# A change to a kernel

A Trainium2 kernel in Tile. Each change is traced through the code before it is run; then its result is given, and at the end why.

## The inputs

From the reference program:

~~~python
D_MODEL = 1024
BATCH = 1
SEQ = 256
DEPTH = 1
NSA_HEADS = 8
NSA_GROUPS = 2
NSA_HPG = NSA_HEADS // NSA_GROUPS
HEAD_DIM = 64
NSA_DIM = NSA_HEADS * HEAD_DIM
NSA_KV_DIM = NSA_GROUPS * HEAD_DIM
CMP_BLOCK = 32
CMP_STRIDE = 16
CMP_HIDDEN = 256
SEL_BLOCK = 64
SEL_TOPN = 16
WINDOW = 512
Q_BLOCK = 128
SEL_Q_BLOCK = 32
FORCE_BONUS = 1.0e4
ATTN_SCALE = HEAD_DIM ** -0.5
RWKV_HEADS = 8
RWKV_HEAD_DIM = 64
RWKV_DIM = RWKV_HEADS * RWKV_HEAD_DIM
LORA_W = 64
LORA_A = 64
LORA_G = 128
RWKV_GN_EPS = 64e-5
N_BUCKETS = 32
MAX_DISTANCE = 128
PEER_HEADS = 8
N_KEYS = 128
N_EXPERTS = N_KEYS * N_KEYS
PEER_KEY_DIM = 128
PEER_HALF = PEER_KEY_DIM // 2
PEER_TOPK = 16
PEER_TOKEN_BLOCK = 128
ALPHA = (2.0 * DEPTH) ** 0.25
BETA = (8.0 * DEPTH) ** -0.25
LN_EPS = 1e-5
NEG = -1e30
RWKV_COLS = 3 * RWKV_DIM + LORA_W + LORA_A + LORA_G
IN_SIZES = (NSA_DIM,) + (NSA_KV_DIM,) * 6 + (3 * NSA_HEADS, RWKV_COLS, 2 * D_MODEL)
D_IN = int(sum(IN_SIZES))
~~~

The reference program's inputs, by name, type and shape:

~~~text
x: float32 [1, 256, 1024]
ln_in_g: float32 [1024]
ln_in_b: float32 [1024]
rel_bias: float32 [32, 8]
w_in: float32 [1, 1024, 5144]
token_mu: float32 [1, 1792]
cmp_pos: float32 [1, 2, 32, 64]
cmp_w1: float32 [1, 2, 2048, 256]
cmp_b1: float32 [1, 2, 256]
cmp_w2: float32 [1, 2, 256, 64]
cmp_b2: float32 [1, 2, 64]
rwkv_w0: float32 [1, 512]
rwkv_w2: float32 [1, 64, 512]
rwkv_a0: float32 [1, 512]
rwkv_a2: float32 [1, 64, 512]
rwkv_g2: float32 [1, 128, 512]
rwkv_k_k: float32 [1, 512]
rwkv_k_a: float32 [1, 512]
rwkv_r_k: float32 [1, 8, 64]
rwkv_lnx_g: float32 [1, 512]
rwkv_lnx_b: float32 [1, 512]
w_o_nsa: float32 [1, 512, 1024]
w_o_rwkv: float32 [1, 512, 1024]
w_out: float32 [1, 1024, 1024]
ln_mix_g: float32 [1, 1024]
ln_mix_b: float32 [1, 1024]
peer_w_query: float32 [1, 1024, 1024]
peer_sub_keys: float32 [1, 8, 2, 128, 64]
peer_u: float32 [1, 16384, 1024]
peer_v: float32 [1, 16384, 1024]
ln_ffn_g: float32 [1, 1024]
ln_ffn_b: float32 [1, 1024]
~~~

## The kernel

This version passes the check below. Parts that the changes do not touch are left out, as marked.

~~~python
import math
from contextlib import ExitStack
import numpy as np
import concourse.bass as bass
import concourse.tile as tile
from concourse import mybir
from concourse._compat import with_exitstack
F32 = mybir.dt.float32
F32R = mybir.dt.float32r
I32 = mybir.dt.int32
U32 = mybir.dt.uint32
AF = mybir.ActivationFunctionType
OP = mybir.AluOpType
AX = mybir.AxisListType
S, D, P = 256, 1024, 128
NT = S // P
KD = D // P
NP = 4
D_IN = 5144
ALPHA = 2.0 ** 0.25
LN_EPS = 1e-5
GN_EPS = 64e-5
NEG = -1e30
DEC = -math.exp(-0.5)
GC0 = 0.044715
GC1 = math.sqrt(2.0 / math.pi)
LEVELS = 7
NG, NT2 = 7, 4
SIDE0, SIDE1 = 24, 2
C_LO, C_G, C_K, C_R, C_V, C_KC, C_VC, C_Q, C_KS, C_KW, C_MG = 0, 1, 2, 6, 10, 14, 15, 16, 20, 21, 22
N_CH = 38
PRM = ["w0", "a0", "k_k", "k_a", "lnx_g", "lnx_b", "r_k"]
CA = [("ident", 128), ("prm", 44), ("lnT", 32)]
CBK = [("bones", 128), ("lora", 512), ("g2", 512), ("lvl", LEVELS * 128), ("scan1", NP * 129)]
CCK = [("flip", 128), ("cm31", 1), ("gsel", 8), ("pos", 32), ("cw2", 256), ("rbd", 32), ("CB", 256)]
CD = [("sk", 1024), ("iota", 16)]
PACKS = [("ca", CA), ("cb", CBK), ("cc", CCK), ("cd", CD)]
def _tables():
    c = {}
    c["ident"] = np.eye(P, dtype=np.float32)
    c["flip"] = c["ident"][::-1]
    c["bones"] = np.kron(np.eye(2), np.ones((64, 64))).astype(np.float32)
    i = np.arange(P)
    lv = np.zeros((P, LEVELS, P), np.float32)
    for l in range(LEVELS):
        b = i >> l
        lv[:, l, :] = ((b[:, None] >> 1) == (b[None, :] >> 1)) & (b[:, None] == b[None, :] + 1)
    c["lvl"] = lv.reshape(P, -1)
    s1 = np.ones((P, NP, 129), np.float32)
    s1[:, :, 0] = 0.0
    c["scan1"] = s1.reshape(P, -1)
    c["cm31"] = (i >= 31).astype(np.float32)[:, None]
    c["gsel"] = (i[:, None] // 16 == np.arange(8)[None, :]).astype(np.float32)
    c["iota"] = np.tile(np.arange(16, dtype=np.float32), (P, 1))
    return c
def _buckets(d):
    d = np.maximum(d, 0)
    large = 16 + (np.log(np.maximum(d, 1).astype(np.float32) / np.float32(16))
                  / np.float32(math.log(128 / 16)) * np.float32(16)).astype(np.int32)
    return np.where(d < 16, d, np.minimum(large, 31))
def layout(inp):
    a = {k: np.asarray(v) for k, v in inp.items()}
    f = np.ascontiguousarray
    o = {}
# ... lines 65 to 80 left out
    cb = np.concatenate([np.arange(896, 1024), np.arange(1152, 1280)])
# ... lines 82 to 102 left out
    rbd = np.zeros((4, 32, 4, 8), np.float32)
# ... lines 104 to 114 left out
                          a["ln_ffn_g"][0], a["ln_ffn_b"][0]], 0))
    s_, t_ = np.arange(P)[:, None], np.arange(P)[None, :]
    am = np.stack([s_ < t_, s_ <= t_], 1)
    o["amask"] = f(am.astype(np.int32))
    u = np.arange(512)
    d = 384 - u - 1
    oh = (np.arange(32)[:, None] == _buckets(d)[None, :]) & (d >= 0)[None, :]
    o["oh1"] = oh.astype(np.float32)
    o["neg1"] = np.tile(np.where(d >= 0, 0.0, NEG).astype(np.float32), (8, 1))
    n = np.arange(16)
# ... lines 125 to 127 left out
    oc = (np.arange(32)[:, None, None] == _buckets(dd)[None]) & ok[None]
    o["oh2"] = f(oc.astype(np.float32).reshape(32, NT, P, 4, 4).transpose(4, 0, 1, 3, 2).reshape(P, NT, 4, P))
    ng = np.where(ok, 0.0, NEG).astype(np.float32).reshape(NT, P, 1, 16).transpose(1, 0, 2, 3)
    c["CB"] = np.broadcast_to(ng, (P, NT, 8, 16)).reshape(P, 256)
    for name, items in PACKS:
        o[name] = f(np.concatenate([c[k] for k, _ in items], 1))
    return o
@with_exitstack
def body(ctx: ExitStack, tc: tile.TileContext, I: dict, out: bass.AP, dbg=None, mark=lambda n: None):
    nc = tc.nc
    V, A, G, T, SY = nc.vector, nc.scalar, nc.gpsimd, nc.tensor, nc.sync
    cp = ctx.enter_context(tc.tile_pool(name="const", bufs=1))
    sb = ctx.enter_context(tc.tile_pool(name="sb", bufs=1))
    bk = ctx.enter_context(tc.tile_pool(name="blk", bufs=1))
    ps = ctx.enter_context(tc.tile_pool(name="psum", bufs=1, space=bass.MemoryType.PSUM))
    dr = ctx.enter_context(tc.tile_pool(name="dram", bufs=1, space=bass.MemoryType.DRAM))
    PSB = {"A": 2, "B": 3, "C": 2, "D": 1}
    def psum(shape, name, tag="C"):
        return ps.tile(shape, F32, name=name, tag=tag, bufs=PSB[tag])
    def gblk(shape, name, dt=F32):
        return bk.tile(shape, dt, name=name, tag="g", bufs=NG)
    def tmp(shape, name, bufs=2):
        return sb.tile(shape, F32, name=name, tag="t_" + name, bufs=bufs)
    def bcast(ap, shape):
        return ap.to_broadcast(shape)
    def t2(shape, name, dt=F32):
        return sb.tile(shape, dt, name=name, tag="t2", bufs=NT2)
    def rt(shape, name):
        return sb.tile(shape, F32, name=name, tag="r_" + name)
    xs = []
    for ti in range(NT):
        x = sb.tile([P, D], F32, name="x", tag="t4", bufs=2)
        (SY, A)[ti].dma_start(x, I["x"][ti * P:(ti + 1) * P, :])
        xs.append(x)
    cs = {}
    def load_pack(name):
        items = dict(PACKS)[name]
        t = cp.tile([P, sum(n for _, n in items)], F32, name=name)
        SY.dma_start(t, I[name])
        off = 0
        for n, w in items:
            cs[n] = t[:, off:off + w]
            off += w
    load_pack("ca")
    ident = cs["ident"]
    prm = cs["prm"]
    mu = prm[:, 0:14]
    pr = {n: prm[:, 14 + 4 * i:18 + 4 * i] for i, n in enumerate(PRM)}
    b2k = prm[:, 42:43]
    lnT = cs["lnT"].rearrange("p (a k) -> p a k", a=4)
    def ln_params(i):
        t = gblk([P, 2, D], "lnp")
        SY.dma_start(t, bass.AP(tensor=I["ln"].tensor, offset=I["ln"].offset + 2 * i * D,
                                ap=[[0, P], [D, 2], [1, D]]))
        return t
# ... lines 183 to 185 left out
        V.tensor_scalar(x, v, eps, None, op0=OP.add)
        oi = o.bitcast(I32)
        V.tensor_scalar(oi, x.bitcast(I32), 1, None, op0=OP.logical_shift_right)
        V.tensor_scalar(oi, oi, -1.0, float(0x5F3759DF), op0=OP.mult, op1=OP.add)
        for _ in range(3):
# ... lines 191 to 197 left out
    def ln_stats(xin, mv):
        st = tmp([P, 2, 6], "lnst")
        xv = xin.rearrange("p (c f) -> p c f", c=2)
        for c in range(2):
            V.bn_stats(st[:, c, :], xv[:, c, :])
        V.bn_aggr(mv, st)
    def layer_norm(xin, o):
        mv = tmp([P, 2], "lnmv")
        ln_stats(xin, mv)
        rs = tmp([P, 1], "lnrs")
        rsqrt_small(rs, mv[:, 1:2], LN_EPS)
        V.tensor_scalar(o, xin, mv[:, 0:1], rs, op0=OP.subtract, op1=OP.mult)
    def copy(i, o, s):
        A.activation(o, s, AF.Copy)
    def transpose_to(dst, src, n, name, tag="C"):
        for k0 in range(0, n, 4):
            m = min(4, n - k0)
            p = psum([P, 4, P], name, tag)
            for k in range(m):
                T.transpose(p[:, k, :], src(k0 + k), ident)
            copy(k0 // 4, dst[:, k0:k0 + m, :], p[:, :m, :])
    def ln_transpose(xn, dst, li):
        for k0 in range(0, KD, 4):
            p = psum([P, 4, P], "pt")
            for k in range(4):
                T.transpose(p[:, k, :], xn[:, (k0 + k) * P:(k0 + k + 1) * P], ident)
            for k in range(4):
                A.activation(dst[:, k0 + k, :], p[:, k, :], AF.Identity, scale=lnT[:, li, k0 + k:k0 + k + 1],
                             bias=lnT[:, li + 1, k0 + k:k0 + k + 1])
    mark('ln_in')
    hs = []
    hd_ = dr.tile([NT, P, D], F32, name="hd")
# ... lines 230 to 232 left out
    for ti in range(NT):
# ... lines 234 to 236 left out
    for ti in range(NT):
        h = sb.tile([P, D], F32, name=f"h{ti}", tag=f"h{ti}")
        V.tensor_scalar(h, xs[ti], mv0[:, ti, 0:1], rs0[:, ti:ti + 1], op0=OP.subtract, op1=OP.mult)
        hs.append(h)
    for ti in range(NT):
        h32 = sb.tile([P, KD, P], F32, name="h32", tag="t4", bufs=2)
        ln_transpose(hs[ti], h32, 0)
        sl = slice(ti * P, (ti + 1) * P)
# ... lines 245 to 248 left out
    def split(hl, w, eng):
        A.activation(hl[0], w, AF.Copy)
        eng.tensor_tensor(hl[1], w, hl[0].bitcast(F32), op=OP.subtract)
    def proj_chunk(p, w, eng):
        hl = gblk([P, 2, KD, P], "hl", F32R)
        split((hl[:, 0], hl[:, 1]), w, eng)
        for k in range(KD):
            T.matmul(p, hl[:, 0, k, :], hTh[:, k, :], start=k == 0, stop=False)
            T.matmul(p, hl[:, 0, k, :], hTl[:, k, :], start=False, stop=False)
            T.matmul(p, hl[:, 1, k, :], hTh[:, k, :], start=False, stop=k == KD - 1)
    def proj_pair(j, eng):
        wa = gblk([P, 2, KD, P], "wa")
        SY.dma_start(wa, I["wa"][j])
        p = psum([P, 2, S], "pp", "A")
        for c in range(2):
            proj_chunk(p[:, c, :], wa[:, c], eng)
        return p
    mark('proj_rw')
    LOG = sb.tile([P, 2, S], F32, name="LOG", tag="LOG")
    KRV = [[sb.tile([P, 4, P], F32, name=f"{n}{ti}", tag=f"{n}{ti}") for n in ("KT", "RT", "VT")]
           for ti in range(NT)]
    for j in range(7):
        p = proj_pair(j, V)
        if j == 1:
            load_pack("cb")
            bones, lora, g2 = cs["bones"], cs["lora"], cs["g2"]
            amask = cp.tile([P, 2, P], I32, name="amask")
            SY.dma_start(amask, I["amask"])
        if j == 3:
            lnp = ln_params(0)
            for ti in range(NT):
                G.tensor_mul(hs[ti], hs[ti], lnp[:, 0, :])
                G.tensor_add(hs[ti], hs[ti], lnp[:, 1, :])
                SY.dma_start(hd_[ti], hs[ti])
        z = sb.tile([P, 2, S + 1], F32, name="z", tag=f"r_Tm{j % 2}")
        V.memset(z[:, :, 0:1], 0.0)
        A.activation(z[:, :, 1:], p, AF.Copy)
        d = sb.tile([P, 2, S], F32, name="zd", tag=f"r_Mm{j % 2}")
        G.tensor_sub(d, z[:, :, 0:S], z[:, :, 1:])
        for c in range(2):
# ... lines 289 to 291 left out
            else:
                for ti in range(NT):
                    o = KRV[ti][(j - 1) // 2][:, 2 * ((j - 1) % 2) + c, :]
                    V.scalar_tensor_tensor(o, d[:, c, ti * P:(ti + 1) * P], m, z[:, c, 1 + ti * P:1 + (ti + 1) * P],
                                           op0=OP.mult, op1=OP.add)
    if dbg:
        dbg("LOG", LOG)
    ASB = [cp.tile([P, 4, 2, 2, P], F32, name=f"ASB{g}") for g in range(2)]
    for g in range(2):
        G.memset(ASB[g].rearrange("p a b c d -> p (a b c d)"), 0.0)
    hp0 = cp.tile([P, 8], F32, name="hp0")
    V.tensor_scalar(hp0[:, 0:4], pr["w0"], 0.5, None, op0=OP.mult)
    V.tensor_scalar(hp0[:, 4:8], pr["a0"], 0.5, None, op0=OP.mult)
    def c4(ap, n=P):
        return bcast(ap[:, :, None], [P, 4, n])
    def rwkv(ti, st_prev):
        sl = slice(ti * P, (ti + 1) * P)
        K, R, Vt = KRV[ti]
        lo = tmp([P, P], "lo", 1)
        A.activation(lo[0:64], LOG[0:64, 0, sl], AF.Tanh)
        A.activation(lo[64:128], LOG[64:128, 0, sl], AF.Copy)
        pw = psum([P, 4, P], "pw", "B")
        pa = psum([P, 4, P], "pa", "B")
        for c in range(4):
            T.matmul(pw[:, c, :], lora[0:64, c * P:(c + 1) * P], lo[0:64], start=True, stop=True)
            T.matmul(pa[:, c, :], lora[64:128, c * P:(c + 1) * P], lo[64:128], start=True, stop=True)
        ld = rt([P, 4, 129], "ld")
        V.memset(ld[:, :, 0:1], 0.0)
        aa = rt([P, 4, P], "aa")
        for c in range(4):
            A.activation(ld[:, c, 1:], pw[:, c, :], AF.Tanh, bias=hp0[:, c:c + 1], scale=0.5)
            A.activation(aa[:, c, :], pa[:, c, :], AF.Tanh, bias=hp0[:, 4 + c:5 + c], scale=0.5)
        V.tensor_scalar(ld[:, :, 1:], ld[:, :, 1:], 0.5 * DEC, 0.5 * DEC, op0=OP.mult, op1=OP.add)
        V.tensor_scalar(aa, aa, 0.5, 0.5, op0=OP.mult, op1=OP.add)
        L = rt([P, 4, 129], "L")
        V.tensor_tensor_scan(L.rearrange("p a b -> p (a b)"), cs["scan1"], ld.rearrange("p a b -> p (a b)"), 0.0,
                             op0=OP.mult, op1=OP.add)
        Lm = tmp([P, 4, 1], "Lm", 1)
        V.tensor_copy(Lm, L[:, :, 64:65])
        eLm = tmp([P, 4, 1], "eLm", 2)
        A.activation(eLm, Lm, AF.Exp)
        V.tensor_sub(L, L, bcast(Lm, [P, 4, 129]))
        Ep = rt([P, 4, 129], "Ep")
        A.activation(Ep, L, AF.Exp)
        En = ld
        A.activation(En, L, AF.Exp, scale=-1.0)
        kx = rt([P, 4, P], "kx")
        V.tensor_mul(kx, K, c4(pr["k_k"]))
        sq = sb.tile([P, 4, P], F32, name="sq", tag="r_Usb")
# ... lines 341 to 345 left out
        V.reciprocal(sq, sq)
        V.tensor_mul(kx, kx, sq)
        k2 = rt([P, 4, P], "k2")
        V.scalar_tensor_tensor(k2, aa, -1.0, c4(pr["k_a"]), op0=OP.add, op1=OP.mult)
        V.scalar_tensor_tensor(k2, k2, 1.0, K, op0=OP.add, op1=OP.mult)
        AR = sb.tile([P, 4, 2, P], F32, name="AR", tag="ab", bufs=2)
        V.scalar_tensor_tensor(AR[:, :, 0, :], kx, -1.0, Ep[:, :, 0:P], op0=OP.mult, op1=OP.mult)
        V.tensor_mul(AR[:, :, 1, :], R, Ep[:, :, 1:])
        BK = sb.tile([P, 2, 4, P], F32, name="BK", tag="ab", bufs=2)
        V.tensor_mul(aa, kx, aa)
        V.tensor_mul(BK[:, 0], aa, En[:, :, 1:])
        V.tensor_mul(BK[:, 1], k2, En[:, :, 1:])
        V.tensor_mul(k2, k2, R)
        V.tensor_mul(k2, k2, c4(pr["r_k"]))
        pbn = psum([P, 4, P], "pn", "B")
        T.matmul(pbn.rearrange("p a b -> p (a b)"), bones, k2.rearrange("p a b -> p (a b)"), start=True, stop=True)
        bon = L[:, :, 0:P]
        V.tensor_mul(bon, pbn, Vt)
        gs = tmp([P, P], "gs", 1)
        A.activation(gs, LOG[:, 1, sl], AF.Tanh, scale=0.5)
        V.tensor_scalar(gs, gs, 0.5, 0.5, op0=OP.mult, op1=OP.add)
        Vn = sb.tile([P, 4, P], F32, name="Vn", tag="r_aa")
        transpose_to(Vn, lambda c: Vt[:, c, :], 4, "pt", "B")
        if dbg and ti == 0:
            dbg("kk", kx); dbg("Ep", Ep); dbg("AR", AR); dbg("BK", BK); dbg("bon", bon)
        if ti:
            V.tensor_mul(st_prev, st_prev, bcast(eLm, [P, 4, 64]))
        Usb = rt([P, 8, 64], "Usb")
        y = kx
        for g in range(2):
            heads = [(2 * g + i // 2, i % 2) for i in range(4)]
            As = ASB[g]
            for i, (c, b) in enumerate(heads):
                r = slice(64 * b, 64 * b + 64)
                pA = psum([P, 2, 2, P], "pA", "B")
                for q in range(2):
                    T.matmul(pA[:, q].rearrange("p a b -> p (a b)"), BK[r, q, c, :],
                             AR[r, c].rearrange("p a b -> p (a b)"), start=True, stop=True)
                V.copy_predicated(As[:, i], bcast(amask[:, None], [P, 2, 2, P]), pA)
            Tm = rt([P, 4, P], f"Tm{g}")
            Mm = rt([P, 4, P], f"Mm{g}")
            Z = rt([P, 4, P], f"Z{g}")
            idb = bcast(ident[:, None, :], [P, 4, P])
            def lvl(l):
                return bcast(cs["lvl"][:, None, l * P:(l + 1) * P], [P, 4, P])
            pz = psum([P, 4, P], "pz", "B")
            for i in range(4):
# ... lines 393 to 399 left out
            for l in range(1, LEVELS):
# ... lines 401 to 410 left out
                for i in range(4):
                    T.matmul(pm[:, i, :], Z[:, i, :], Mm[:, i, :], start=True, stop=True)
                V.tensor_add(Mm, pm, Mm)
                yield None, None
            W = rt([P, 4, 64], "W")
            for b in range(2):
                pW = psum([P, 2, 64], "pW", "B")
                r = slice(64 * b, 64 * b + 64)
                for q in range(2):
                    c = 2 * g + q
                    T.matmul(pW[:, q, :], As[:, 2 * q + b, 1, 0, :], Vn[:, c, r], start=True, stop=ti == 0)
                    if ti:
                        T.matmul(pW[:, q, :], AR[r, c, 0, :], st_prev[r, c, :], start=False, stop=True)
                copy(g, W[:, b:4:2, :], pW)
            pU = psum([P, 4, 64], "pW", "B")
            for i in range(4):
                T.matmul(pU[:, i, :], Mm[:, i, :], W[:, i, :], start=True, stop=True)
            copy(g + 1, Usb[:, 4 * g:4 * g + 4, :], pU)
            pY = psum([P, 2, P], "pY", "B")
            for i, (c, b) in enumerate(heads):
                r = slice(64 * b, 64 * b + 64)
                T.matmul(pY[r, c - 2 * g, :], Usb[:, 4 * g + i, :], As[:, i, 0, 1, :], start=True, stop=False)
                T.matmul(pY[r, c - 2 * g, :], Vn[:, c, r], As[:, i, 1, 1, :], start=False, stop=ti == 0)
                if ti:
                    T.matmul(pY[r, c - 2 * g, :], st_prev[r, c, :], AR[r, c, 1, :], start=False, stop=True)
            A.activation(y[:, 2 * g:2 * g + 2, :], pY, AF.Copy)
        st = None
        if ti == 0:
            BKn = [sb.tile([P, 4, P], F32, name=f"BKn{q}", tag=f"r_Tm{q}") for q in range(2)]
            for q in range(2):
                transpose_to(BKn[q], lambda c: BK[:, q, c, :], 4, "pt", "B")
            pS = psum([P, 4, 64], "pW", "B")
            for c in range(4):
                for b in range(2):
                    r = slice(64 * b, 64 * b + 64)
                    T.matmul(pS[r, c, :], BKn[0][:, c, r], Usb[:, 2 * c + b, :], start=True, stop=False)
                    T.matmul(pS[r, c, :], BKn[1][:, c, r], Vn[:, c, r], start=False, stop=True)
            st = cp.tile([P, 4, 64], F32, name="state")
            V.tensor_mul(st, pS, bcast(Ep[:, :, 128:129], [P, 4, 64]))
        sq = ld[:, :, 0:P]
        f2 = lambda t: t.rearrange("p a b -> p (a b)")
        pm1 = psum([P, 4, P], "pn", "B")
        T.matmul(f2(pm1), bones, f2(y), start=True, stop=True)
        V.scalar_tensor_tensor(y, pm1, -1.0 / 64, y, op0=OP.mult, op1=OP.add)
        V.tensor_mul(sq, y, y)
        pv1 = psum([P, 4, P], "pn", "B")
        T.matmul(pv1, bones, sq, start=True, stop=True)
# ... lines 458 to 469 left out
        V.tensor_mul(yr, y, pg)
        yield yr, st
    mark('rwkv0')
    for yr0, st in rwkv(0, None):
        pass
    mark('bias')
    load_pack("cc")
    oh1 = t2([32, 512], "oh1")
    SY.dma_start(oh1, I["oh1"])
    rb = cp.tile([32, 8], F32, name="rb")
    SY.dma_start(rb, I["rel_bias"])
    neg1 = t2([8, 512], "neg1")
    SY.dma_start(neg1, I["neg1"])
    oh2 = sb.tile([P, NT, 4, P], F32, name="oh2", tag="t4", bufs=2)
    SY.dma_start(oh2, I["oh2"])
    CB = cs["CB"].rearrange("p (t h n) -> p t h n", t=NT, h=8)
    rbd, pos = cs["rbd"], cs["pos"].rearrange("p (a b) -> p a b", a=2)
    cw2 = cs["cw2"].rearrange("p (a b c) -> p a b c", a=2, b=2)
    cb1 = t2([32, 512], "cb1")
    SY.dma_start(cb1, bass.AP(tensor=I["cb1"].tensor, offset=I["cb1"].offset, ap=[[0, 32], [1, 512]]))
    cb2 = cp.tile([P, 64], F32, name="cb2")
    SY.dma_start(cb2, bass.AP(tensor=I["cb2"].tensor, offset=I["cb2"].offset, ap=[[0, P], [1, 64]]))
    pb = psum([8, 512], "pb")
    T.matmul(pb, rb, oh1, start=True, stop=True)
    ext = t2([8, 512], "ext")
    V.tensor_add(ext, pb, neg1)
    extd = dr.tile([8, 512], F32, name="extd")
    G.dma_start(extd, ext)
    BH = cp.tile([P, 8, 256], F32, name="BH")
    for q in range(4):
        hk = t2([P, 2, 256], "hk")
        G.dma_start(hk, bass.AP(tensor=extd.tensor, offset=extd.offset + 128 + 1024 * q,
                                ap=[[1, P], [512, 2], [1, 256]]))
# ... lines 503 to 505 left out
    for ti in range(NT):
# ... lines 507 to 511 left out
    def plain_pair(j, name, short=False):
        p = proj_pair(j, G)
        t = t2([P, 2, S], name) if short else sb.tile([P, 2, S], F32, name=name, tag=name)
        copy(j, t, p)
        return t
    mark('proj_nsa')
    CC = plain_pair(C_KC // 2, "CC", True)
    QT = [plain_pair(C_Q // 2 + i, f"QT{i}") for i in range(2)]
    KK = plain_pair(C_KS // 2, "KK")
    wb = gblk([P, 2, KD, P], "wb")
    SY.dma_start(wb, I["wb"])
    wbs = [gblk([P, 2, KD, P], f"wb{q}", F32R) for q in range(2)]
    split(wbs, wb, G)
    VN = sb.tile([P, NT, 256], F32, name="VN", tag="VN")
    for ti in range(NT):
        p = psum([P, 2, P], "pp", "A")
        sl = slice(ti * P, (ti + 1) * P)
# ... lines 529 to 537 left out
    GTt = sb.tile([24, S], F32, name="GTt", tag="GTt")
    copy(0, GTt, p[0:24, :])
    load_pack("cd")
    sk = cs["sk"].rearrange("p (a b) -> p a b", a=8)
    mark('cmp')
    cw1 = []
    for i in range(4):
        t = gblk([P, 8, 256], "cw1")
        SY.dma_start(t, I["cw1"][i].rearrange("p (j n) -> p j n", n=256))
        cw1.append(t)
    p1 = psum([32, 512], "pc1")
    for kv in range(2):
        X = t2([P, 16, 2, 16], "X")
        for g in range(2):
            ks = t2([P, 272], "ks")
            V.memset(ks[:, 240:272], 0.0)
            G.dma_start(ks[0:64, 0:256], CC[64 * g:64 * g + 64, kv, :])
            G.dma_start(ks[64:128, 0:255], CC[64 * g:64 * g + 64, kv, 1:256])
            kap = ks[:]
            src = bass.AP(tensor=kap.tensor, offset=kap.offset, ap=[list(kap.ap[0]), [2, 8], [16, 16]])
            V.tensor_add(X[:, 0:8, g, :], src, bcast(pos[:, kv, 0:8, None], [P, 8, 16]))
            src = bass.AP(tensor=kap.tensor, offset=kap.offset + 16, ap=[list(kap.ap[0]), [2, 8], [16, 16]])
            V.tensor_add(X[:, 8:16, g, :], src, bcast(pos[:, kv, 8:16, None], [P, 8, 16]))
        for jj in range(16):
            T.matmul(p1[:, kv * 256:kv * 256 + 256], X[:, jj].rearrange("p g n -> p (g n)"),
                     cw1[2 * kv + jj // 8][:, jj % 8, :], start=jj == 0, stop=jj == 15)
    u = t2([32, 512], "cu")
    V.tensor_add(u, p1, cb1)
    u2 = t2([32, 512], "cu2")
    V.tensor_mul(u2, u, u)
    V.tensor_scalar(u2, u2, GC0, 1.0, op0=OP.mult, op1=OP.add)
    V.tensor_mul(u2, u2, u)
    A.activation(u2, u2, AF.Tanh, scale=GC1)
    V.scalar_tensor_tensor(u, u2, 1.0, u, op0=OP.add, op1=OP.mult)
    pT = psum([P, 4, 32], "pc2")
    for i in range(4):
        T.transpose(pT[:, i, :], u[:, i * P:(i + 1) * P], ident[0:32, 0:32])
    HT = cp.tile([P, 4, 32], F32, name="HT")
    V.tensor_copy(HT, pT)
    pk = psum([P, 32], "pc3")
    w2d = t2([P, 2, 2, 64], "w2d")
    V.tensor_copy(w2d, bcast(cw2[:, 0, :, None, :], [P, 2, 2, 64]))
    for m in range(2):
        T.matmul(pk, w2d[:, m].rearrange("p a b -> p (a b)"), HT[:, m, :], start=m == 0, stop=m == 1)
    kcT = cp.tile([P, 16], F32, name="kcT")
    for g in range(2):
        V.tensor_scalar(kcT[64 * g:64 * g + 64, :], pk[64 * g:64 * g + 64, 16 * g:16 * g + 16], 0.5,
                        b2k[64 * g:64 * g + 64, :], op0=OP.mult, op1=OP.add)
    HV = t2([P, 2, 4, 32], "HV")
    V.tensor_copy(HV, bcast(HT[:, 2:4, None, :], [P, 2, 4, 32]))
    pv = psum([P, 64], "pc4")
    for m in range(2):
        T.matmul(pv, HV[:, m].rearrange("p a b -> p (a b)"), cw2[:, 1, m, :], start=m == 0, stop=m == 1)
    vt = tmp([P, 64], "vt", 1)
    V.scalar_tensor_tensor(vt, pv, 0.5, cb2, op0=OP.mult, op1=OP.add)
    VC = cp.tile([P, 4, 2, 64], F32, name="VC")
    for g in range(8):
        V.tensor_scalar(VC[:, g // 2, g % 2, :], vt, cs["gsel"][:, g:g + 1], None, op0=OP.mult)
    if dbg:
        dbg("kcT", kcT); dbg("VC", VC)
    def nsa(ti):
        sl = slice(ti * P, (ti + 1) * P)
        ns = P * (ti + 1)
        gt = tmp([P, 8, 3], "gt", 1)
        pg = psum([P, 24], "pt")
        T.transpose(pg, GTt[:, sl], ident[0:24, 0:24])
        A.activation(gt.rearrange("p a b -> p (a b)"), pg, AF.Tanh, scale=0.5)
        V.tensor_scalar(gt, gt, 0.5, 0.5, op0=OP.mult, op1=OP.add)
        lc = tmp([P, 8, 16], "lc", 1)
        for b in range(2):
            pL = psum([P, 4, 16], "pL")
            r = slice(64 * b, 64 * b + 64)
            for i in range(4):
                T.matmul(pL[:, i, :], QT[i // 2][r, i % 2, sl], kcT[r, :], start=True, stop=True)
            V.scalar_tensor_tensor(lc[:, 4 * b:4 * b + 4], pL, 0.125, CB[:, ti, 4 * b:4 * b + 4], op0=OP.mult, op1=OP.add)
        cmx = tmp([P, 8], "cmx", 1)
        V.tensor_reduce(cmx, lc, axis=AX.X, op=OP.max)
        V.tensor_sub(lc, lc, bcast(cmx[:, :, None], [P, 8, 16]))
        A.activation(lc, lc, AF.Exp)
        V.tensor_reduce(cmx, lc, axis=AX.X, op=OP.add)
        V.reciprocal(cmx, cmx)
        V.tensor_mul(cmx, cmx, gt[:, :, 0])
        if ti == 0:
            V.tensor_scalar(cmx, cmx, cs["cm31"], None, op0=OP.mult)
# ... lines 622 to 626 left out
        PcT = tmp([P, P], "PcT", 1)
        A.activation(PcT, pct, AF.Copy)
        pO = psum([P, 4, P], "pO", "D")
        for i in range(4):
            T.matmul(pO[:, i, :], VC[:, i].rearrange("p g d -> p (g d)"), PcT, start=True, stop=False)
            for b in range(2):
                h = 4 * b + i
                r = slice(64 * b, 64 * b + 64)
                pq = psum([P, 2, 256], "pq")
                for w in range(2):
                    T.matmul(pq[:, w, 0:ns], QT[i // 2][r, i % 2, sl], KK[r, w, 0:ns], start=True, stop=True)
                s_ = t2([P, 2, 256], "s")
                V.scalar_tensor_tensor(s_[:, :, 0:ns], pq[:, :, 0:ns], 0.125,
                                       bcast(BH[:, h:h + 1, 256 - ns:256], [P, 2, ns]), op0=OP.mult, op1=OP.add)
                sm = tmp([P, 3, 2], "sm", 4)
                V.tensor_reduce(sm[:, 0], s_[:, :, 0:ns], axis=AX.X, op=OP.max, negate=True)
                for w in range(2):
                    A.activation(s_[:, w, 0:ns], s_[:, w, 0:ns], AF.Exp, bias=sm[:, 0, w:w + 1],
                                 accum_out=sm[:, 1, w:w + 1])
                V.reciprocal(sm[:, 2], sm[:, 1])
# ... lines 647 to 663 left out
    TG = [[sb.tile([P, 8, P], F32, name=f"TG{ti}{q}", tag=f"h{q}" if ti == 0 else f"TG1{q}") for q in range(2)]
          for ti in range(NT)]
    def gates():
        mark('gates')
        for j in range(8):
            p = proj_pair(C_MG // 2 + j, G)
            for ti in range(NT):
                A.activation(TG[ti][j // 4][:, 2 * (j % 4):2 * (j % 4) + 2, :], p[:, :, ti * P:(ti + 1) * P], AF.Tanh, scale=0.5)
    def merge(ti, yn, yr):
        sl = slice(ti * P, (ti + 1) * P)
# ... lines 674 to 678 left out
        mT = sb.tile([P, 8, P], F32, name="mT", tag="t4", bufs=2)
# ... lines 680 to 698 left out
        h = sb.tile([P, D], F32, name=f"h{ti}", tag=f"h{ti}")
        SY.dma_start(h, hd_[ti])
        A.activation(h, h, AF.Copy, scale=ALPHA)
# ... lines 702 to 709 left out
        xT = sb.tile([P, 8, P], F32, name="x2T", tag="t4", bufs=2)
# ... lines 711 to 714 left out
    def retrieve(ti, xT):
        GATE = tmp([P, 8, 16], "GATE", 2)
        IDU = sb.tile([P, 8, 16], U32, name="IDU", tag="IDU", bufs=2)
# ... lines 718 to 722 left out
        for hd in range(8):
# ... lines 724 to 735 left out
            tix = sb.tile([P, 2, 16], U32, name="tix", tag="tix", bufs=2)
# ... lines 737 to 739 left out
                V.match_replace(sc[:, p_, :], tv[:, p_, 0:8], sc[:, p_, :], -3e38)
                V.max(tv[:, p_, 8:16], sc[:, p_, :])
                V.max_index(tix[:, p_, 8:16], tv[:, p_, 8:16], sc[:, p_, :])
            cand = tmp([P, 16, 16], "cand", 2)
            V.tensor_add(cand, bcast(tv[:, 0, :, None], [P, 16, 16]), bcast(tv[:, 1, None, :], [P, 16, 16]))
            cf = cand.rearrange("p a b -> p (a b)")
            top = tmp([P, 16], "top", 2)
            ps_ = sb.tile([P, 2, 16], U32, name="posn", tag="posn", bufs=2)
# ... lines 748 to 753 left out
            V.tensor_scalar(ps_[:, 0, :], ps_[:, 0, :], 4, None, op0=OP.logical_shift_right)
            pf = tmp([P, 2, 16], "pf", 2)
            V.tensor_copy(pf, ps_)
            tf = tmp([P, 2, 16], "tf", 2)
            V.tensor_copy(tf, tix)
            V.tensor_scalar(tf[:, 0, :], tf[:, 0, :], 128.0, None, op0=OP.mult)
            eq = tmp([P, 2, 16, 16], "eq", 1)
            for q in range(2):
                V.tensor_tensor(eq[:, q], bcast(pf[:, q, :, None], [P, 16, 16]),
                                bcast(cs["iota"][:, None, :], [P, 16, 16]), op=OP.is_equal)
                V.tensor_mul(eq[:, q], eq[:, q], bcast(tf[:, q, None, :], [P, 16, 16]))
            pf2 = tmp([P, 2, 16], "pf2", 2)
            V.tensor_reduce(pf2, eq, axis=AX.X, op=OP.add)
            V.tensor_add(IDU[:, hd, :], pf2[:, 0, :], pf2[:, 1, :])
            nm = tmp([P, 3], "nm", 2)
            V.tensor_scalar(nm[:, 0:1], top[:, 0:1], -1.0, None, op0=OP.mult)
            A.activation(top, top, AF.Exp, bias=nm[:, 0:1], accum_out=nm[:, 1:2])
            V.reciprocal(nm[:, 2:3], nm[:, 1:2])
            V.tensor_scalar(GATE[:, hd, :], top, nm[:, 2:3], 0.5, op0=OP.mult, op1=OP.mult)
# ... lines 773 to 791 left out
        for _ in experts(ti, x2, acc, *prev):
# ... lines 793 to 813 left out
    def finish(ti, x2, acc):
        lp = ln_params(2)
        o = sb.tile([P, D], F32, name="o", tag="t4", bufs=2)
        for n in range(2):
            V.scalar_tensor_tensor(o[:, n * 512:(n + 1) * 512], x2[:, n * 512:(n + 1) * 512], ALPHA, acc[n],
                                   op0=OP.mult, op1=OP.add)
        layer_norm(o, o)
        V.tensor_mul(o, o, lp[:, 0, :])
        V.tensor_add(o, o, lp[:, 1, :])
        SY.dma_start(out[ti * P:(ti + 1) * P, :], o)
# ... lines 824 to 843 left out
    for _ in mix(0):
# ... lines 845 to 852 left out
    for n, _ in enumerate(peer(0, acc0, *xa)):
# ... lines 854 to 856 left out
    for _ in side:
# ... lines 858 to 862 left out
    for _ in res["main1"]:
# ... lines 864 to 866 left out
def kernel(**inputs):
# ... lines 868 to 872 left out
    for n, a in arrs.items():
        aps[n] = nc.dram_tensor(f"in_{n}_dram", a.shape, mybir.dt.from_np(a.dtype), kind="ExternalInput").ap()
        feeds[f"in_{n}_dram"] = np.ascontiguousarray(a)
    o = nc.dram_tensor("out_0_dram", (S, D), F32, kind="ExternalOutput").ap()
# ... lines 877 to 881 left out
~~~

## The check

Each version is built for the chip and then run in the instruction-level simulator with its race detector on. The run must end, and the outputs must be finite and agree with the reference within bounds. A version can fail by a data race, a semaphore race, a deadlock, NaN or inf, wrong values, a read of memory that it has not written, or a refusal by the build. The simulator fills memory that was never written with NaN and refuses most reads of bytes that still belong to an earlier tile. Tile gives a tile its slot at its first write; tiles of one tag take their slots in the order in which the code first writes them, while other ready work may be reordered; a deadlock over slots is found when the kernel is built.

## Change 1, to the kernel above

~~~diff
--- before.py
+++ after.py
@@ -1,5 +1,6 @@
 import math
 from contextlib import ExitStack
+import ml_dtypes
 import numpy as np
 import concourse.bass as bass
 import concourse.tile as tile
@@ -7,7 +8,9 @@
 from concourse._compat import with_exitstack
 F32 = mybir.dt.float32
 F32R = mybir.dt.float32r
+BF16 = mybir.dt.bfloat16
 I32 = mybir.dt.int32
+U8 = mybir.dt.uint8
 U32 = mybir.dt.uint32
 AF = mybir.ActivationFunctionType
 OP = mybir.AluOpType
@@ -31,10 +34,12 @@
 N_CH = 38
 PRM = ["w0", "a0", "k_k", "k_a", "lnx_g", "lnx_b", "r_k"]
 CA = [("ident", 128), ("prm", 44), ("lnT", 32)]
-CBK = [("bones", 128), ("lora", 512), ("g2", 512), ("lvl", LEVELS * 128), ("scan1", NP * 129)]
-CCK = [("flip", 128), ("cm31", 1), ("gsel", 8), ("pos", 32), ("cw2", 256), ("rbd", 32), ("CB", 256)]
+CBK = [("bones", 128), ("lora", 512), ("g2", 512)]
+CBF = [("lvl", LEVELS * 128), ("scan1", NP * 129)]
+CC0 = [("flip", 128), ("pos", 32), ("cw2", 256), ("rbd", 32), ("sum4", 32)]
+CCK = [("cm31", 1), ("gsel", 8), ("CB", 256)]
 CD = [("sk", 1024), ("iota", 16)]
-PACKS = [("ca", CA), ("cb", CBK), ("cc", CCK), ("cd", CD)]
+PACKS = [("ca", CA), ("cb", CBK), ("cbf", CBF), ("cc0", CC0), ("cc", CCK), ("cd", CD)]
 def _tables():
     c = {}
     c["ident"] = np.eye(P, dtype=np.float32)
@@ -51,6 +56,7 @@
     c["scan1"] = s1.reshape(P, -1)
     c["cm31"] = (i >= 31).astype(np.float32)[:, None]
     c["gsel"] = (i[:, None] // 16 == np.arange(8)[None, :]).astype(np.float32)
+    c["sum4"] = np.tile(np.eye(32, dtype=np.float32), (4, 1))
     c["iota"] = np.tile(np.arange(16, dtype=np.float32), (P, 1))
     return c
 def _buckets(d):
@@ -115,7 +121,7 @@
                           a["ln_ffn_g"][0], a["ln_ffn_b"][0]], 0))
     s_, t_ = np.arange(P)[:, None], np.arange(P)[None, :]
     am = np.stack([s_ < t_, s_ <= t_], 1)
-    o["amask"] = f(am.astype(np.int32))
+    o["amask"] = f(am.astype(np.uint8))
     u = np.arange(512)
     d = 384 - u - 1
     oh = (np.arange(32)[:, None] == _buckets(d)[None, :]) & (d >= 0)[None, :]
@@ -131,6 +137,7 @@
     c["CB"] = np.broadcast_to(ng, (P, NT, 8, 16)).reshape(P, 256)
     for name, items in PACKS:
         o[name] = f(np.concatenate([c[k] for k, _ in items], 1))
+    o["cbf"] = o["cbf"].astype(ml_dtypes.bfloat16)
     return o
 @with_exitstack
 def body(ctx: ExitStack, tc: tile.TileContext, I: dict, out: bass.AP, dbg=None, mark=lambda n: None):
@@ -162,7 +169,11 @@
     cs = {}
     def load_pack(name):
         items = dict(PACKS)[name]
-        t = cp.tile([P, sum(n for _, n in items)], F32, name=name)
+        w = sum(n for _, n in items)
+        if name == "cc0":
+            t = sb.tile([P, w], F32, name=name, tag="t4", bufs=2)
+        else:
+            t = cp.tile([P, w], BF16 if name == "cbf" else F32, name=name)
         SY.dma_start(t, I[name])
         off = 0
         for n, w in items:
@@ -271,8 +282,9 @@
         p = proj_pair(j, V)
         if j == 1:
             load_pack("cb")
+            load_pack("cbf")
             bones, lora, g2 = cs["bones"], cs["lora"], cs["g2"]
-            amask = cp.tile([P, 2, P], I32, name="amask")
+            amask = cp.tile([P, 2, P], U8, name="amask")
             SY.dma_start(amask, I["amask"])
         if j == 3:
             lnp = ln_params(0)
@@ -299,6 +311,9 @@
     ASB = [cp.tile([P, 4, 2, 2, P], F32, name=f"ASB{g}") for g in range(2)]
     for g in range(2):
         G.memset(ASB[g].rearrange("p a b c d -> p (a b c d)"), 0.0)
+    ARZ = cp.tile([P, 2, 4, 2, P], F32, name="ARZ")
+    for b in range(2):
+        G.memset(ARZ[64 - 64 * b:128 - 64 * b, b].rearrange("p a b c -> p (a b c)"), 0.0)
     hp0 = cp.tile([P, 8], F32, name="hp0")
     V.tensor_scalar(hp0[:, 0:4], pr["w0"], 0.5, None, op0=OP.mult)
     V.tensor_scalar(hp0[:, 4:8], pr["a0"], 0.5, None, op0=OP.mult)
@@ -307,20 +322,23 @@
     def rwkv(ti, st_prev):
         sl = slice(ti * P, (ti + 1) * P)
         K, R, Vt = KRV[ti]
-        lo = tmp([P, P], "lo", 1)
-        A.activation(lo[0:64], LOG[0:64, 0, sl], AF.Tanh)
-        A.activation(lo[64:128], LOG[64:128, 0, sl], AF.Copy)
-        pw = psum([P, 4, P], "pw", "B")
-        pa = psum([P, 4, P], "pa", "B")
+        lo = tmp([P, 2, P], "lo", 1)
+        G.memset(lo[64:128, 0, :], 0.0)
+        G.memset(lo[0:64, 1, :], 0.0)
+        A.activation(lo[0:64, 0, :], LOG[0:64, 0, sl], AF.Tanh)
+        A.activation(lo[64:128, 1, :], LOG[64:128, 0, sl], AF.Copy)
+        pwa = []
         for c in range(4):
-            T.matmul(pw[:, c, :], lora[0:64, c * P:(c + 1) * P], lo[0:64], start=True, stop=True)
-            T.matmul(pa[:, c, :], lora[64:128, c * P:(c + 1) * P], lo[64:128], start=True, stop=True)
+            if c % 2 == 0:
+                pwa.append(psum([P, 2, 2, P], "pw", "B"))
+            T.matmul(pwa[-1][:, c % 2].rearrange("p a b -> p (a b)"), lora[:, c * P:(c + 1) * P],
+                     lo.rearrange("p a b -> p (a b)"), start=True, stop=True)
         ld = rt([P, 4, 129], "ld")
         V.memset(ld[:, :, 0:1], 0.0)
         aa = rt([P, 4, P], "aa")
         for c in range(4):
-            A.activation(ld[:, c, 1:], pw[:, c, :], AF.Tanh, bias=hp0[:, c:c + 1], scale=0.5)
-            A.activation(aa[:, c, :], pa[:, c, :], AF.Tanh, bias=hp0[:, 4 + c:5 + c], scale=0.5)
+            A.activation(ld[:, c, 1:], pwa[c // 2][:, c % 2, 0, :], AF.Tanh, bias=hp0[:, c:c + 1], scale=0.5)
+            A.activation(aa[:, c, :], pwa[c // 2][:, c % 2, 1, :], AF.Tanh, bias=hp0[:, 4 + c:5 + c], scale=0.5)
         V.tensor_scalar(ld[:, :, 1:], ld[:, :, 1:], 0.5 * DEC, 0.5 * DEC, op0=OP.mult, op1=OP.add)
         V.tensor_scalar(aa, aa, 0.5, 0.5, op0=OP.mult, op1=OP.add)
         L = rt([P, 4, 129], "L")
@@ -348,10 +366,11 @@
         k2 = rt([P, 4, P], "k2")
         V.scalar_tensor_tensor(k2, aa, -1.0, c4(pr["k_a"]), op0=OP.add, op1=OP.mult)
         V.scalar_tensor_tensor(k2, k2, 1.0, K, op0=OP.add, op1=OP.mult)
-        AR = sb.tile([P, 4, 2, P], F32, name="AR", tag="ab", bufs=2)
-        V.scalar_tensor_tensor(AR[:, :, 0, :], kx, -1.0, Ep[:, :, 0:P], op0=OP.mult, op1=OP.mult)
-        V.tensor_mul(AR[:, :, 1, :], R, Ep[:, :, 1:])
-        BK = sb.tile([P, 2, 4, P], F32, name="BK", tag="ab", bufs=2)
+        for b in range(2):
+            r = slice(64 * b, 64 * b + 64)
+            V.scalar_tensor_tensor(ARZ[r, b, :, 0, :], kx[r], -1.0, Ep[r, :, 0:P], op0=OP.mult, op1=OP.mult)
+            V.tensor_mul(ARZ[r, b, :, 1, :], R[r], Ep[r, :, 1:])
+        BK = sb.tile([P, 2, 4, P], F32, name="BK", tag="bk")
         V.tensor_mul(aa, kx, aa)
         V.tensor_mul(BK[:, 0], aa, En[:, :, 1:])
         V.tensor_mul(BK[:, 1], k2, En[:, :, 1:])
@@ -367,20 +386,19 @@
         Vn = sb.tile([P, 4, P], F32, name="Vn", tag="r_aa")
         transpose_to(Vn, lambda c: Vt[:, c, :], 4, "pt", "B")
         if dbg and ti == 0:
-            dbg("kk", kx); dbg("Ep", Ep); dbg("AR", AR); dbg("BK", BK); dbg("bon", bon)
+            dbg("kk", kx); dbg("Ep", Ep); dbg("BK", BK); dbg("bon", bon)
         if ti:
-            V.tensor_mul(st_prev, st_prev, bcast(eLm, [P, 4, 64]))
+            V.tensor_mul(st_prev, st_prev, bcast(eLm, [P, 4, P]))
         Usb = rt([P, 8, 64], "Usb")
         y = kx
         for g in range(2):
             heads = [(2 * g + i // 2, i % 2) for i in range(4)]
             As = ASB[g]
             for i, (c, b) in enumerate(heads):
-                r = slice(64 * b, 64 * b + 64)
                 pA = psum([P, 2, 2, P], "pA", "B")
                 for q in range(2):
-                    T.matmul(pA[:, q].rearrange("p a b -> p (a b)"), BK[r, q, c, :],
-                             AR[r, c].rearrange("p a b -> p (a b)"), start=True, stop=True)
+                    T.matmul(pA[:, q].rearrange("p a b -> p (a b)"), BK[:, q, c, :],
+                             ARZ[:, b, c].rearrange("p a b -> p (a b)"), start=True, stop=True)
                 V.copy_predicated(As[:, i], bcast(amask[:, None], [P, 2, 2, P]), pA)
             Tm = rt([P, 4, P], f"Tm{g}")
             Mm = rt([P, 4, P], f"Mm{g}")
@@ -413,40 +431,39 @@
                 V.tensor_add(Mm, pm, Mm)
                 yield None, None
             W = rt([P, 4, 64], "W")
+            pW = psum([P, 4, P], "pW", "B")
+            for i, (c, b) in enumerate(heads):
+                T.matmul(pW[:, i, :], As[:, i, 1, 0, :], Vn[:, c, :], start=True, stop=ti == 0)
+                if ti:
+                    T.matmul(pW[:, i, :], ARZ[:, b, c, 0, :], st_prev[:, c, :], start=False, stop=True)
             for b in range(2):
-                pW = psum([P, 2, 64], "pW", "B")
-                r = slice(64 * b, 64 * b + 64)
-                for q in range(2):
-                    c = 2 * g + q
-                    T.matmul(pW[:, q, :], As[:, 2 * q + b, 1, 0, :], Vn[:, c, r], start=True, stop=ti == 0)
-                    if ti:
-                        T.matmul(pW[:, q, :], AR[r, c, 0, :], st_prev[r, c, :], start=False, stop=True)
-                copy(g, W[:, b:4:2, :], pW)
-            pU = psum([P, 4, 64], "pW", "B")
+                copy(g, W[:, b:4:2, :], pW[:, b:4:2, 64 * b:64 * b + 64])
+            pU = psum([P, 4, P], "pW", "B")
             for i in range(4):
-                T.matmul(pU[:, i, :], Mm[:, i, :], W[:, i, :], start=True, stop=True)
-            copy(g + 1, Usb[:, 4 * g:4 * g + 4, :], pU)
+                T.matmul(pU[:, i, :], Mm[:, i, :], W[:, i - i % 2:i - i % 2 + 2, :].rearrange("p a b -> p (a b)"),
+                         start=True, stop=True)
+            for b in range(2):
+                copy(g, Usb[:, 4 * g + b:4 * g + 4:2, :], pU[:, b:4:2, 64 * b:64 * b + 64])
             pY = psum([P, 2, P], "pY", "B")
             for i, (c, b) in enumerate(heads):
                 r = slice(64 * b, 64 * b + 64)
                 T.matmul(pY[r, c - 2 * g, :], Usb[:, 4 * g + i, :], As[:, i, 0, 1, :], start=True, stop=False)
                 T.matmul(pY[r, c - 2 * g, :], Vn[:, c, r], As[:, i, 1, 1, :], start=False, stop=ti == 0)
                 if ti:
-                    T.matmul(pY[r, c - 2 * g, :], st_prev[r, c, :], AR[r, c, 1, :], start=False, stop=True)
+                    T.matmul(pY[r, c - 2 * g, :], st_prev[:, c, r], ARZ[:, b, c, 1, :], start=False, stop=True)
             A.activation(y[:, 2 * g:2 * g + 2, :], pY, AF.Copy)
         st = None
         if ti == 0:
             BKn = [sb.tile([P, 4, P], F32, name=f"BKn{q}", tag=f"r_Tm{q}") for q in range(2)]
             for q in range(2):
                 transpose_to(BKn[q], lambda c: BK[:, q, c, :], 4, "pt", "B")
-            pS = psum([P, 4, 64], "pW", "B")
+            pS = psum([P, 4, P], "pW", "B")
             for c in range(4):
-                for b in range(2):
-                    r = slice(64 * b, 64 * b + 64)
-                    T.matmul(pS[r, c, :], BKn[0][:, c, r], Usb[:, 2 * c + b, :], start=True, stop=False)
-                    T.matmul(pS[r, c, :], BKn[1][:, c, r], Vn[:, c, r], start=False, stop=True)
-            st = cp.tile([P, 4, 64], F32, name="state")
-            V.tensor_mul(st, pS, bcast(Ep[:, :, 128:129], [P, 4, 64]))
+                T.matmul(pS[:, c, :], BKn[0][:, c, :], Usb[:, 2 * c:2 * c + 2, :].rearrange("p a b -> p (a b)"),
+                         start=True, stop=False)
+                T.matmul(pS[:, c, :], BKn[1][:, c, :], Vn[:, c, :], start=False, stop=True)
+            st = cp.tile([P, 4, P], F32, name="state")
+            V.tensor_mul(st, pS, bcast(Ep[:, :, 128:129], [P, 4, P]))
         sq = ld[:, :, 0:P]
         f2 = lambda t: t.rearrange("p a b -> p (a b)")
         pm1 = psum([P, 4, P], "pn", "B")
@@ -473,6 +490,7 @@
     for yr0, st in rwkv(0, None):
         pass
     mark('bias')
+    load_pack("cc0")
     load_pack("cc")
     oh1 = t2([32, 512], "oh1")
     SY.dma_start(oh1, I["oh1"])
@@ -485,8 +503,6 @@
     CB = cs["CB"].rearrange("p (t h n) -> p t h n", t=NT, h=8)
     rbd, pos = cs["rbd"], cs["pos"].rearrange("p (a b) -> p a b", a=2)
     cw2 = cs["cw2"].rearrange("p (a b c) -> p a b c", a=2, b=2)
-    cb1 = t2([32, 512], "cb1")
-    SY.dma_start(cb1, bass.AP(tensor=I["cb1"].tensor, offset=I["cb1"].offset, ap=[[0, 32], [1, 512]]))
     cb2 = cp.tile([P, 64], F32, name="cb2")
     SY.dma_start(cb2, bass.AP(tensor=I["cb2"].tensor, offset=I["cb2"].offset, ap=[[0, P], [1, 64]]))
     pb = psum([8, 512], "pb")
@@ -517,7 +533,11 @@
     mark('proj_nsa')
     CC = plain_pair(C_KC // 2, "CC", True)
     QT = [plain_pair(C_Q // 2 + i, f"QT{i}") for i in range(2)]
-    KK = plain_pair(C_KS // 2, "KK")
+    KK = sb.tile([P, 2, 2, S], F32, name="KK", tag="KK")
+    pk = proj_pair(C_KS // 2, G)
+    for b in range(2):
+        G.memset(KK[64 - 64 * b:128 - 64 * b, b].rearrange("p a b -> p (a b)"), 0.0)
+        copy(0, KK[64 * b:64 * b + 64, b], pk[64 * b:64 * b + 64])
     wb = gblk([P, 2, KD, P], "wb")
     SY.dma_start(wb, I["wb"])
     wbs = [gblk([P, 2, KD, P], f"wb{q}", F32R) for q in range(2)]
@@ -545,7 +565,7 @@
         t = gblk([P, 8, 256], "cw1")
         SY.dma_start(t, I["cw1"][i].rearrange("p (j n) -> p j n", n=256))
         cw1.append(t)
-    p1 = psum([32, 512], "pc1")
+    p4 = psum([P, 512], "pc1")
     for kv in range(2):
         X = t2([P, 16, 2, 16], "X")
         for g in range(2):
@@ -559,8 +579,15 @@
             src = bass.AP(tensor=kap.tensor, offset=kap.offset + 16, ap=[list(kap.ap[0]), [2, 8], [16, 16]])
             V.tensor_add(X[:, 8:16, g, :], src, bcast(pos[:, kv, 8:16, None], [P, 8, 16]))
         for jj in range(16):
-            T.matmul(p1[:, kv * 256:kv * 256 + 256], X[:, jj].rearrange("p g n -> p (g n)"),
-                     cw1[2 * kv + jj // 8][:, jj % 8, :], start=jj == 0, stop=jj == 15)
+            q = jj % 4
+            T.matmul(p4[32 * q:32 * q + 32, kv * 256:kv * 256 + 256], X[:, jj].rearrange("p g n -> p (g n)"),
+                     cw1[2 * kv + jj // 8][:, jj % 8, :], start=jj < 4, stop=jj >= 12, tile_position=(0, 32 * q))
+    s4 = t2([P, 512], "s4")
+    copy(0, s4, p4)
+    p1 = psum([32, 512], "pc1")
+    T.matmul(p1, cs["sum4"], s4, start=True, stop=True)
+    cb1 = t2([32, 512], "cb1")
+    SY.dma_start(cb1, bass.AP(tensor=I["cb1"].tensor, offset=I["cb1"].offset, ap=[[0, 32], [1, 512]]))
     u = t2([32, 512], "cu")
     V.tensor_add(u, p1, cb1)
     u2 = t2([32, 512], "cu2")
@@ -572,16 +599,17 @@
     pT = psum([P, 4, 32], "pc2")
     for i in range(4):
         T.transpose(pT[:, i, :], u[:, i * P:(i + 1) * P], ident[0:32, 0:32])
-    HT = cp.tile([P, 4, 32], F32, name="HT")
+    HT = t2([P, 4, 32], "HT")
     V.tensor_copy(HT, pT)
     pk = psum([P, 32], "pc3")
     w2d = t2([P, 2, 2, 64], "w2d")
     V.tensor_copy(w2d, bcast(cw2[:, 0, :, None, :], [P, 2, 2, 64]))
     for m in range(2):
         T.matmul(pk, w2d[:, m].rearrange("p a b -> p (a b)"), HT[:, m, :], start=m == 0, stop=m == 1)
-    kcT = cp.tile([P, 16], F32, name="kcT")
+    kcT = cp.tile([P, 2, 16], F32, name="kcT")
+    G.memset(kcT.rearrange("p a b -> p (a b)"), 0.0)
     for g in range(2):
-        V.tensor_scalar(kcT[64 * g:64 * g + 64, :], pk[64 * g:64 * g + 64, 16 * g:16 * g + 16], 0.5,
+        V.tensor_scalar(kcT[64 * g:64 * g + 64, g, :], pk[64 * g:64 * g + 64, 16 * g:16 * g + 16], 0.5,
                         b2k[64 * g:64 * g + 64, :], op0=OP.mult, op1=OP.add)
     HV = t2([P, 2, 4, 32], "HV")
     V.tensor_copy(HV, bcast(HT[:, 2:4, None, :], [P, 2, 4, 32]))
@@ -604,12 +632,13 @@
         A.activation(gt.rearrange("p a b -> p (a b)"), pg, AF.Tanh, scale=0.5)
         V.tensor_scalar(gt, gt, 0.5, 0.5, op0=OP.mult, op1=OP.add)
         lc = tmp([P, 8, 16], "lc", 1)
+        pL = psum([P, 4, 2, 16], "pL")
+        for i in range(4):
+            T.matmul(pL[:, i].rearrange("p b n -> p (b n)"), QT[i // 2][:, i % 2, sl],
+                     kcT.rearrange("p b n -> p (b n)"), start=True, stop=True)
         for b in range(2):
-            pL = psum([P, 4, 16], "pL")
-            r = slice(64 * b, 64 * b + 64)
-            for i in range(4):
-                T.matmul(pL[:, i, :], QT[i // 2][r, i % 2, sl], kcT[r, :], start=True, stop=True)
-            V.scalar_tensor_tensor(lc[:, 4 * b:4 * b + 4], pL, 0.125, CB[:, ti, 4 * b:4 * b + 4], op0=OP.mult, op1=OP.add)
+            V.scalar_tensor_tensor(lc[:, 4 * b:4 * b + 4], pL[:, :, b, :], 0.125, CB[:, ti, 4 * b:4 * b + 4],
+                                   op0=OP.mult, op1=OP.add)
         cmx = tmp([P, 8], "cmx", 1)
         V.tensor_reduce(cmx, lc, axis=AX.X, op=OP.max)
         V.tensor_sub(lc, lc, bcast(cmx[:, :, None], [P, 8, 16]))
@@ -632,9 +661,8 @@
             for b in range(2):
                 h = 4 * b + i
                 r = slice(64 * b, 64 * b + 64)
-                pq = psum([P, 2, 256], "pq")
-                for w in range(2):
-                    T.matmul(pq[:, w, 0:ns], QT[i // 2][r, i % 2, sl], KK[r, w, 0:ns], start=True, stop=True)
+                pq = psum([P, 2, ns], "pq")
+                T.matmul(pq[:, :, 0:ns], QT[i // 2][:, i % 2, sl], KK[:, b, :, 0:ns], start=True, stop=True)
                 s_ = t2([P, 2, 256], "s")
                 V.scalar_tensor_tensor(s_[:, :, 0:ns], pq[:, :, 0:ns], 0.125,
                                        bcast(BH[:, h:h + 1, 256 - ns:256], [P, 2, ns]), op0=OP.mult, op1=OP.add)
@@ -740,7 +768,7 @@
                 V.match_replace(sc[:, p_, :], tv[:, p_, 0:8], sc[:, p_, :], -3e38)
                 V.max(tv[:, p_, 8:16], sc[:, p_, :])
                 V.max_index(tix[:, p_, 8:16], tv[:, p_, 8:16], sc[:, p_, :])
-            cand = tmp([P, 16, 16], "cand", 2)
+            cand = tmp([P, 16, 16], "cand", 1)
             V.tensor_add(cand, bcast(tv[:, 0, :, None], [P, 16, 16]), bcast(tv[:, 1, None, :], [P, 16, 16]))
             cf = cand.rearrange("p a b -> p (a b)")
             top = tmp([P, 16], "top", 2)
@@ -757,13 +785,13 @@
             tf = tmp([P, 2, 16], "tf", 2)
             V.tensor_copy(tf, tix)
             V.tensor_scalar(tf[:, 0, :], tf[:, 0, :], 128.0, None, op0=OP.mult)
-            eq = tmp([P, 2, 16, 16], "eq", 1)
+            pf2 = tmp([P, 2, 16], "pf2", 2)
             for q in range(2):
-                V.tensor_tensor(eq[:, q], bcast(pf[:, q, :, None], [P, 16, 16]),
+                eq = tmp([P, 16, 16], "eq", 1)
+                V.tensor_tensor(eq, bcast(pf[:, q, :, None], [P, 16, 16]),
                                 bcast(cs["iota"][:, None, :], [P, 16, 16]), op=OP.is_equal)
-                V.tensor_mul(eq[:, q], eq[:, q], bcast(tf[:, q, None, :], [P, 16, 16]))
-            pf2 = tmp([P, 2, 16], "pf2", 2)
-            V.tensor_reduce(pf2, eq, axis=AX.X, op=OP.add)
+                V.tensor_mul(eq, eq, bcast(tf[:, q, None, :], [P, 16, 16]))
+                V.tensor_reduce(pf2[:, q, :], eq, axis=AX.X, op=OP.add)
             V.tensor_add(IDU[:, hd, :], pf2[:, 0, :], pf2[:, 1, :])
             nm = tmp([P, 3], "nm", 2)
             V.tensor_scalar(nm[:, 0:1], top[:, 0:1], -1.0, None, op0=OP.mult)
~~~

### Trace

1. Hunks in order.
- `lvl` and `scan1` move to a bf16 pack `cbf`. `flip`, `pos`, `cw2`, `rbd` and a new `sum4` move to `cc0`, in tag `t4`. `amask` becomes uint8.
- `ARZ`, constant, [P,2,4,2,P], replaces `AR`; `BK` gets tag `bk`.
- `lo` becomes [P,2,P], and `pwa` replaces `pw`/`pa`.
- `pA`, `pW`, `pU`, `pY`, `pS` and `state` use full 128-row contractions.
- `KK` becomes [P,2,2,S], `kcT` [P,2,16]; `pL` and `pq` are reshaped.
- `p4` runs four column tiles, then `s4` and `sum4`; `cb1` and `HT` move in tag `t2`.
- `cand` drops to one buffer; `eq` is split per q.

2. Packs. Does every name exist before use? `load_pack("cbf")` runs at j == 1, before `rwkv`; `lvl` covers columns 0:896 and `scan1` 896:1412. The array is cast to bf16 on the host, so the SY DMA casts nothing. The entries are 0 and 1, exact in bf16. `scan1` is a Vector stream beside fp32 `ld`; the Trainium skill describes Vector compute as fp32 internally, with operands converted on load. The reads of `lvl` are partly in omitted lines. `amask` holds 0 and 1 in uint8 and its one printed read is the predicate of `copy_predicated`; as a one-byte integer it may start at any address. The Trainium skill does not say which predicate widths that instruction takes.

3. `cc0` in `t4`, two slots. Its width is 128+32+256+32+32 = 480 floats, 1920 bytes, inside a 4096-byte slot. Could it starve the tag? Earlier tiles are two `x` and two `h32`, all last used before the projections end. Then come `cc0` and `oh2`, one slot each. The next printed user in execution order is `mT` or `x2T`, reached through `mix(0)`, after the `cmp` section. The last printed read of `cc0` is `cw2[:, 1, m, :]` in the `pv` matmuls, before that. `oh2` is consumed in the bias section. No cycle appears; omitted lines could read `flip` or `rbd`, but nothing printed does so later.

4. LoRA. `lo[64:128, 0]` and `lo[0:64, 1]` are zeroed and the other halves written by activations, so all 128 rows are defined. Column block 0 gives the w half and block 1 the a half. For c = 0, 1 the first `pwa` tile takes 2×256 fp32, one 2 KiB bank; c = 2, 3 take the second. Reads use `pwa[c // 2][:, c % 2, 0 or 1, :]`. Two of the three `B` slots are live. Closed.

5. `ARZ`. For b = 0, rows 64:128 are zeroed and rows 0:64 written; for b = 1 the reverse. Is any byte undefined? Both a = 0 and a = 1 slices are written for all four c, and zeros cover the opposite half. The Vector inputs `kx[r]`, `Ep[r]`, `R[r]` start in one quadrant together. `pA` then contracts 128 rows with the other head zeroed, equal to the former 64-row product. The ti = 1 writes fall on the same tile as the ti = 0 reads, and Tile orders that by its access history. The zero halves are never overwritten.

6. `pW`, `pU`, `Usb`. Head i = 2(c−2g)+b. `pW[:, i]` holds both heads' columns; `pW[:, b:4:2, 64b:64b+64]` takes i = b and b+2, its own columns. In `pU`, i = 3 uses `W[:, 2:4]`, columns 64:128 being W[3]; the copy takes exactly those. For g = 1, b = 1 the `Usb` slice 5:8:2 is heads 5 and 7. Each of `pW` and `pU` is 4×128 fp32, one bank. A start clears bits, not data, and each accumulating pair is issued before the next start in the code; TensorE matmuls complete in program order. Does the scheduler keep that order within the tile? Tile leaves same-bank TensorE pairs in queue order, so the tracked writes stand as coded.

7. State. `pS[:, c, :]` has cross-head blocks. Do they leak? In `pW`, zero rows of `ARZ[:, b, c, 0]` remove the other head's keys, and the column pick removes its values. In `pY`, `st_prev[:, c, r]` picks the values and the `ARZ` zeros remove the keys. The blocks are finite, so zero times them is zero. `eLm` and `Ep[:, :, 128:129]` broadcast along 128. Exact.

8. `KK`, `kcT`. `KK[64:128, 0]` and `KK[0:64, 1]` are zeroed and the others copied from `pk`, shape [64,2,256]. `pk` is rebound later, after its reads. `pq` is [P,2,ns]: 256 or 512 fp32, at most one bank, with a matching [P,2,ns] moving operand. `kcT` is zeroed whole, then its diagonal halves written; `pL[:, :, b, :]` is [P,4,16], matching `lc`.

9. `p4`. jj = 0..3 start quadrants 0..3, jj = 4 adds to quadrant 0, jj = 12..15 stop. Interleaved groups in one bank: does one start clear another? The Trainium skill puts the cleared zone at bank × written quadrant, and q separates the quadrants. kv = 1 starts clear bits over finished kv = 0 columns, but the data stays. The tiles differ in column only, (0, 32q), matching output partitions 32q, so the row-tile collision does not arise. `sum4` is four stacked identities, so `p1[m]` sums rows m, 32+m, 64+m, 96+m: all sixteen jj. Correct.

10. `t2`, four slots. kv = 0 holds `CC`, `X`, `ks`, `ks`. kv = 1's `X` takes a released `ks`. Then `s4`, `cb1`, `u`, `u2` fill four once `CC` and the last tiles finish. `HT` follows `s4`, which is released by the `sum4` matmul, or `cb1`, released by the add. `w2d` and `HV` replace `u`, `u2` or `cb1`; `HT` ends at `HV` and the `pk` matmuls. Every wait points backwards. In tag `C`, `p4` frees after `s4`.

11. `eq` and `cand`. Each `eq` is reduced into `pf2[:, q]` before the next is first written, on one engine. Both halves of `pf2` are written before the add. `cand`'s remaining reads are partly omitted; one buffer serializes heads without a visible cycle.

12. Space. Growth in bytes: `ARZ` 8192, `bk` 4096, `KK` 2048, `state` 1024, `lo` 512, `kcT` 64: 15936. Savings: `ab` 8192 if no omitted tile keeps it, packs 2824+1792, `amask` 768, `HT` 512, `cand` 1024, `eq` 1024: 16136. Net is 200 bytes smaller on printed lines. The total cannot be formed.

13. No fault was found. The riskiest new access is the interleaved accumulation in `p4`, closed by `start=jj < 4` with quadrant-separated outputs. The remaining doubts are the uint8 predicate and the unseen space total. A pass is forecast.

Verdict before the run: it passes the check (chance of passing: 79 in 100).

### Result

The version passed the check.

## Why change 1 passed

A near version deadlocked:

~~~text
DeadlockException: Deadlock detected!
Tile X_1477 (needed by I-1482, InstTensorTensor from kernel.py::577) is waiting for a slot of tag 't2' of pool 'sb' (bufs=4); all of that tag's slots are held by CC_1193, cb1_1093, cc0_1081, ks_1478.
Tile k2_3000 (needed by I-3001, InstTensorScalarPtr from kernel.py::364) is waiting for a slot of tag 'r_k2' of pool 'sb' (bufs=1); all of that tag's slots are held by k2_690.
Tile hl_1772 (needed by I-1773, InstActivation from kernel.py::258) is waiting for a slot of tag 'g' of pool 'blk' (bufs=7); all of that tag's slots are held by cw1_1468, cw1_1470, cw1_1472, cw1_1474, hTh_76, hTl_77, wa_1769.
[cut]
~~~

From that version to this one:

~~~diff
--- before.py
+++ after.py
@@ -171,5 +171,8 @@
         items = dict(PACKS)[name]
         w = sum(n for _, n in items)
-        t = t2([P, w], name) if name == "cc0" else cp.tile([P, w], BF16 if name == "cbf" else F32, name=name)
+        if name == "cc0":
+            t = sb.tile([P, w], F32, name=name, tag="t4", bufs=2)
+        else:
+            t = cp.tile([P, w], BF16 if name == "cbf" else F32, name=name)
         SY.dma_start(t, I[name])
         off = 0
@@ -501,6 +504,4 @@
     rbd, pos = cs["rbd"], cs["pos"].rearrange("p (a b) -> p a b", a=2)
     cw2 = cs["cw2"].rearrange("p (a b c) -> p a b c", a=2, b=2)
-    cb1 = t2([32, 512], "cb1")
-    SY.dma_start(cb1, bass.AP(tensor=I["cb1"].tensor, offset=I["cb1"].offset, ap=[[0, 32], [1, 512]]))
     cb2 = cp.tile([P, 64], F32, name="cb2")
     SY.dma_start(cb2, bass.AP(tensor=I["cb2"].tensor, offset=I["cb2"].offset, ap=[[0, P], [1, 64]]))
@@ -586,4 +587,6 @@
     p1 = psum([32, 512], "pc1")
     T.matmul(p1, cs["sum4"], s4, start=True, stop=True)
+    cb1 = t2([32, 512], "cb1")
+    SY.dma_start(cb1, bass.AP(tensor=I["cb1"].tensor, offset=I["cb1"].offset, ap=[[0, 32], [1, 512]]))
     u = t2([32, 512], "cu")
     V.tensor_add(u, p1, cb1)
~~~

The place that could most easily have broken is tag `t2`, four slots, at the first `X`. `ks` is written first by `V.memset(ks[:, 240:272], 0.0)`, so `X` needs its own slot while `ks` is live.

In the near version `CC_1193`, `cb1_1093`, `cc0_1081` and `ks_1478` held all four, and `X_1477` waited. Each holder was needed further on. `CC` feeds the later `ks` tiles. `cb1` waits for `V.tensor_add(u, p1, cb1)`. `cc0` carries `pos`, `sum4` and `cw2`. `ks` is released by the very adds that write `X`. The `hl_1772` line likely follows, since the four `cw1` tiles wait for matmuls on `X`; the `k2_3000` line is likely downstream too.

The passing version puts `cc0` in `tag="t4", bufs=2` and first writes `cb1` after the `sum4` matmul. `CC`, `ks`, `X` and the second `ks` then fit in four slots. In `t4`, `cc0` and `oh2` take the two slots, and the next printed users, `mT` and `x2T`, come after the compression section. The original kernel also loaded `cb1` early, but had no `cc0` in `t2`, so two slots stayed free beside `CC` and `cb1`. The rule comes from the message and the check: all slots held, every release behind the waiting write.

On a chip. No chip run of this version is shown, and a pass in the simulator leaves that open.

The trace in hindsight. The forecast was right. Steps 3 and 10 decided it: they walked `t4` and `t2` and found only backward waits. The recounts hold: `cc0` is 480 floats, 1920 bytes; growth is 15936 and savings 16136 bytes. Step 10 lists holders rather than first-write order, in which `ks` precedes `X`; its count of four still stands. The result settles, for the build and the simulator, the uint8 predicate and the unseen space total left open in steps 2, 12 and 13, and bears out the bf16 `scan1` stream that step 2 argued for. Steps 2, 3, 11 and 12 leaned partly on left-out lines.

To carry over. When a change moves a long-lived constant into a rotating tag, count the tiles held across that tag's tightest point in first-write order, and check that one slot remains for the tile whose write releases another.
